# A change to a kernel

A Trainium2 kernel in Tile for eight cores. Each change is traced through the code before it is run; then its result is given, and at the end why.

## The inputs

From the reference program:

~~~python
D_MODEL = 2048
BATCH = 1
SEQ = 256
DEPTH = 1
GDN_HEADS = 8
GDN_HEAD_DIM = 128
GDN_WIDTH = GDN_HEADS * GDN_HEAD_DIM
CONV_WIDTH = 4
GDN_CHUNK = 64
MOBA_HEADS = 8
MOBA_HEAD_DIM = 128
MOBA_WIDTH = MOBA_HEADS * MOBA_HEAD_DIM
MOBA_BLOCK = 256
MOBA_TOPK = 3
MOBA_QCHUNK = 128
NORM_EPS = 1e-6
NEG_INF = -1e30
SPLITS = (3 * GDN_WIDTH, GDN_WIDTH, GDN_HEADS, GDN_HEADS, 3 * MOBA_WIDTH, MOBA_WIDTH, D_MODEL, D_MODEL)
IN_WIDTH = 3 * GDN_WIDTH + GDN_WIDTH + 2 * GDN_HEADS + 3 * MOBA_WIDTH + MOBA_WIDTH + 2 * D_MODEL
kernel_name = "hybrid_gdn_moba_gated_merge"
_drawn_inputs = setup_float32
def setup_float32(seed: int = 0) -> dict:
    key = jax.random.key(0)
    ks = jax.random.split(key, 12)
    f32 = jnp.float32
    x = jax.random.normal(ks[0], (BATCH, SEQ, D_MODEL), f32)
    pre_norm_w = 1.0 + 0.05 * jax.random.normal(ks[1], (DEPTH, D_MODEL), f32)
    w_in = jax.random.normal(ks[2], (DEPTH, D_MODEL, IN_WIDTH), f32) * (D_MODEL ** -0.5)
    conv_w = jax.random.normal(ks[3], (DEPTH, CONV_WIDTH, 3 * GDN_WIDTH), f32) * (CONV_WIDTH ** -0.5)
    a_log = jnp.log(jax.random.uniform(ks[4], (DEPTH, GDN_HEADS), f32, minval=1.0, maxval=16.0))
    dt = jnp.exp(jax.random.uniform(ks[5], (DEPTH, GDN_HEADS), f32, minval=np.log(1e-3), maxval=np.log(1e-1)))
    dt_bias = dt + jnp.log(-jnp.expm1(-dt))
    gdn_norm_w = 1.0 + 0.05 * jax.random.normal(ks[6], (DEPTH, GDN_HEAD_DIM), f32)
    w_branch_a = jax.random.normal(ks[7], (DEPTH, GDN_WIDTH, D_MODEL), f32) * (GDN_WIDTH ** -0.5)
    w_branch_b = jax.random.normal(ks[8], (DEPTH, MOBA_WIDTH, D_MODEL), f32) * (MOBA_WIDTH ** -0.5)
    w_out = jax.random.normal(ks[9], (DEPTH, D_MODEL, D_MODEL), f32) * (D_MODEL ** -0.5)
    post_norm_w = 1.0 + 0.05 * jax.random.normal(ks[10], (DEPTH, D_MODEL), f32)
    return {"x": x, "pre_norm_w": pre_norm_w, "w_in": w_in, "conv_w": conv_w, "a_log": a_log,
            "dt_bias": dt_bias, "gdn_norm_w": gdn_norm_w, "w_branch_a": w_branch_a,
            "w_branch_b": w_branch_b, "w_out": w_out, "post_norm_w": post_norm_w}
def setup_float32(seed=0):
    import zlib
    import numpy as np
    out = dict(_drawn_inputs(seed))
    spreads = {}
    factors = {}
    for name, (base, spread) in spreads.items():
        noise = np.random.default_rng([zlib.crc32(name.encode()), seed]).standard_normal(out[name].shape)
        drawn = base * np.exp(spread * noise) if base else spread * noise
        out[name] = __import__('jax').numpy.asarray(drawn.astype(out[name].dtype))
    for name, factor in factors.items():
        out[name] = (out[name] * factor).astype(out[name].dtype)
    return out
def setup_inputs():
    return {k: jnp.asarray(v).astype(jnp.bfloat16) for k, v in setup_float32(0).items()}
~~~

## The kernel

This version passes the check below. Parts that the changes do not touch are left out, as marked.

~~~python
# ... lines 1 to 10 stand in the diff
def input_shard_spec():
    return {
        "w_branch_a": (None, None, MESH),
        "w_branch_b": (None, None, MESH),
        "w_out": (None, None, MESH),
        "post_norm_w": (None, MESH),
# ... lines 17 to 79 stand in the diff
        nc.vector.memset(ones_b[:], 1.0)
        identf = T([128, 128], F32, "identf")
        nc.gpsimd.affine_select(out=identf[:], in_=ones_f[:], pattern=[[-1, 128]], compare_op=ALU.is_equal,
                                fill=0.0, base=0, channel_multiplier=1)
        identb = T([128, 128], BF, "identb")
        nc.vector.tensor_copy(identb[:], identf[:])
        tri_f = T([128, 128], F32, "tri_f")
        nc.gpsimd.affine_select(out=tri_f[:], in_=ones_f[:], pattern=[[1, 128]], compare_op=ALU.is_ge,
                                fill=0.0, base=0, channel_multiplier=-1)
        zb = T([128, 128], BF, "zb")
        nc.vector.memset(zb[:], 0.0)
        m_incl = T([128, 128], BF, "m_incl")
        nc.gpsimd.affine_select(out=m_incl[:], in_=zb[:], pattern=[[-1, 128]], compare_op=ALU.is_ge,
                                fill=NEG, base=0, channel_multiplier=1)
# ... lines 94 to 101 stand in the diff
                                    pattern=[[-b, 128 // b], [0, b]], compare_op=ALU.is_ge,
                                    fill=0.0, base=0, channel_multiplier=1)
            nc.gpsimd.affine_select(out=t[:].rearrange("p (n b) -> p n b", b=b),
                                    in_=t[:].rearrange("p (n b) -> p n b", b=b),
# ... lines 106 to 127 stand in the diff
        nc.tensor.matmul(ps_s[:], lhsT=ones_f[0:1, :], rhs=sc2f[:], start=True, stop=True)
        negA = T([128, 1], F32, "negA")
# ... lines 130 to 142 stand in the diff
        for c in range(4):
            for t in range(2):
                nc.scalar.activation(junk[:], xt[:, t, c * 512:(c + 1) * 512], ACTF.Square,
                                     accum_out=ssx[:, t, c:c + 1])
            pt = P([128, 4, 256], "tr", 2, f"pt{c}", BF)
            for k in range(4):
                for t in range(2):
# ... lines 150 to 156 stand in the diff
        nc.vector.tensor_scalar(ms[:], ssum[:], 1.0 / 2048, EPS, op0=ALU.mult, op1=ALU.add)
        rstd = T([128, 2], F32, "rstd")
        nc.gpsimd.tensor_tensor(rstd[:], ms[:], half_n[:], ALU.pow)
        ps_rb = P([128, 256], "m", 1, "ps_rb")
        for t in range(2):
            nc.tensor.matmul(ps_rb[:, t * 128:(t + 1) * 128], lhsT=rstd[:, t:t + 1].to_broadcast([128, 128]),
# ... lines 163 to 168 stand in the diff
                nc.tensor.matmul(p[:], lhsT=w[:, k, c0:c0 + 128], rhs=hT[:, k, :], start=(k == 0), stop=(k == 15))
            return p
        def proj_t(w, n, name, tag="pj", bufs=2):
            p = P([128, 2, n], tag, bufs, name)
            for t in range(2):
                for k in range(16):
                    nc.tensor.matmul(p[:, t, :], lhsT=hT[:, k, t * 128:(t + 1) * 128], rhs=w[:, k, 0:n],
                                     start=(k == 0), stop=(k == 15))
            return p
        ps_ba = proj_t(wba, 16, "ps_ba")
        ba = T([128, 2, 16], F32, "ba")
        for t in range(2):
            nc.vector.tensor_scalar(ba[:, t, :], ps_ba[:, t, :], rstd[:, t:t + 1], None, op0=ALU.mult)
        zg = T([128, 2], F32, "zg")
        nc.vector.tensor_scalar(zg[:], ba[:, :, bass.ds(pid_v + 8, 1)], dtb[:], None, op0=ALU.add)
        bcol = T([128, 2], F32, "bcol")
        nc.vector.tensor_copy(bcol[:], ba[:, :, bass.ds(pid_v, 1)])
        zabs = T([128, 2], F32, "zabs")
        nc.vector.scalar_tensor_tensor(zabs[:], zg[:], -1.0, zg[:], op0=ALU.mult, op1=ALU.min)
# ... lines 188 to 200 stand in the diff
        nc.tensor.matmul(ps_gc[:, 0:2], lhsT=tri_f[:], rhs=gcol[:], start=True, stop=True)
        nc.tensor.matmul(ps_gc[:, 2:4], lhsT=ones_f[:], rhs=gcol[:], start=True, stop=True)
        gc = T([128, 4], F32, "gc")
        nc.vector.tensor_copy(gc[:], ps_gc[:])
        ngc = T([128, 2], F32, "ngc")
        nc.vector.tensor_scalar(ngc[:], gc[:, 0:2], -1.0, None, op0=ALU.mult)
        eg1 = T([128, 1], F32, "eg1")
        nc.scalar.activation(eg1[:], gc[:, 1:2], ACTF.Exp)
        ekd = T([128, 1], F32, "ekd")
        nc.scalar.activation(ekd[:], gc[:, 0:1], ACTF.Exp, scale=-1.0, bias=gc[:, 2:3])
        dti = T([128, 2, 128], F32, "dti")
        dts = T([128, 2, 128], F32, "dts")
        for t in range(2):
            for m, o in ((m_str, dts), (m_incl, dti)):
                pd = P([128, 128], "g", 3, f"pd{t}")
                nc.tensor.matmul(pd[:], lhsT=gcol[:, t:t + 1].to_broadcast([128, 128]), rhs=tri_f[:],
                                 start=True, stop=False)
                nc.tensor.matmul(pd[:], lhsT=m[:], rhs=identb[:], start=False, stop=True)
                nc.scalar.activation(o[:, t, :], pd[:], ACTF.Exp, bias=ngc[:, t:t + 1])
        ps_eb = P([128, 128], "m", 1, "ps_eb")
# ... lines 221 to 240 stand in the diff
        for t in range(2):
            nc.tensor.matmul(ps_sk[:, t:t + 1], lhsT=sqk[:, t * 128:(t + 1) * 128], rhs=ones_b[:, 0:1],
                             start=True, stop=True)
        ssk = T([128, 2], F32, "ssk")
        nc.vector.tensor_scalar(ssk[:], ps_sk[:], 4 * EPS, None, op0=ALU.add)
        rk2 = T([128, 2], F32, "rk2")
        nc.vector.reciprocal(rk2[:], ssk[:])
        cc_ = T([128, 2], F32, "cc_")
# ... lines 249 to 356 stand in the diff
        for t in range(2):
            nc.tensor.matmul(ps_sq[:, t:t + 1], lhsT=sqq[:, t * 128:(t + 1) * 128], rhs=ones_b[:, 0:1],
                             start=True, stop=True)
        eq = T([128, 2], F32, "eq")
        nc.vector.tensor_scalar(eq[:], ps_sq[:], 4 * EPS, EPS * 128, op0=ALU.add, op1=ALU.mult)
        AT = T([128, 2, 128], BF, "AT")
        for t in range(2):
            pa = P([128, 128], "g", 3, f"pa{t}")
            nc.tensor.matmul(pa[:], lhsT=kT[:, t * 128:(t + 1) * 128], rhs=qT[:, t * 128:(t + 1) * 128],
                             start=True, stop=True)
# ... lines 367 to 405 stand in the diff
            po.append(p)
        mo_ = T([128, 2], F32, "mo_")
# ... lines 408 to 434 stand in the diff
            n = 128 * (t + 1)
            pq = P([128, n], "m", 1, f"pq{t}")
            for c in range(t + 1):
                nc.tensor.matmul(pq[:, c * 128:(c + 1) * 128], lhsT=mq[:, t * 128:(t + 1) * 128],
                                 rhs=mk[:, c * 128:(c + 1) * 128], start=True, stop=(c < t))
            nc.tensor.matmul(pq[:, t * 128:n], lhsT=identb[:], rhs=m_incl[:], start=False, stop=True)
            mx = T([128, 1], F32, f"mx{t}")
            nc.vector.reduce_max(mx[:], pq[:], axis=AX.X)
            nmx = T([128, 1], F32, f"nmx{t}")
            nc.vector.tensor_scalar(nmx[:], mx[:], -scale, None, op0=ALU.mult)
            pe = T([128, n], F32, f"pe{t}")
            sm = T([128, 1], F32, f"sm{t}")
            nc.scalar.activation(pe[:], pq[:], ACTF.Exp, bias=nmx[:], scale=scale, accum_out=sm[:])
# ... lines 448 to 451 left out
            pr.append(pb)
        ppt = P([128, 3, 128], "tr", 2, "ppt", BF)
        nc.tensor.transpose(ppt[:, 0, :], pr[0][:], identb[:])
        nc.tensor.transpose(ppt[:, 1, :], pr[1][:, 0:128], identb[:])
        nc.tensor.transpose(ppt[:, 2, :], pr[1][:, 128:256], identb[:])
        pts = T([128, 3, 128], BF, "pts")
        nc.scalar.copy(pts[:], ppt[:])
        pob = P([128, 256], "m", 1, "pob")
# ... lines 460 to 474 stand in the diff
        for nm, w in (("a", w_ga), ("b", w_gb)):
            for c in range(2):
                p = proj_c(w, f"pg_{nm}{c}", c0=c * 128)
                g = T([128, 256], F32, f"gg_{nm}{c}")
                nc.vector.tensor_tensor(g[:], p[:], rbc[:], ALU.mult)
# ... lines 480 to 549 stand in the diff
~~~

## The check

Each version is built for the chip and then run in the instruction-level simulator with its race detector on. The run must end, and the outputs must be finite and agree with the reference within bounds. A version can fail by a data race, a semaphore race, a deadlock, NaN or inf, wrong values, a read of memory that it has not written, or a refusal by the build. The simulator fills memory that was never written with NaN and refuses most reads of bytes that still belong to an earlier tile. Tile gives a tile its slot at its first write; tiles of one tag take their slots in the order in which the code first writes them, while other ready work may be reordered; a deadlock over slots is found when the kernel is built.

## Change 1, to the kernel above

~~~diff
--- before.py
+++ after.py
@@ -1,10 +1,19 @@
 from concourse import mybir
 import concourse.bass as bass
+from concourse.libnrt import (
+    TRN2_NUM_CORES_PER_NODE as NODE,
+    PhysicalAddress,
+    get_dma_mask_from_physical,
+    logical_to_physical_core_id,
+)
+from concourse.kernels.custom_comms.operand import DstId, remote_transfer
 ALU = mybir.AluOpType
 ACTF = mybir.ActivationFunctionType
 AX = mybir.AxisListType
 BF = mybir.dt.bfloat16
 F32 = mybir.dt.float32
+F16 = mybir.dt.float16
+SYNC = mybir.DependencyInfo(mybir.DependencyClass.Sync, mybir.DependencyReason.DATA)
 NEG = -1e30
 EPS = 1e-6
 MESH = ("core_a", "core_b", "hbm")
@@ -17,63 +26,98 @@
         "a_log": (None, MESH),
         "dt_bias": (None, MESH),
     }
+def pair_plan(node_id_4):
+    phys = [logical_to_physical_core_id(lg, node_id_4, trn_type="TRN2") for lg in range(NODE)]
+    out = {}
+    for lg, ps in enumerate(phys):
+        taken, writes = 0, []
+        for pd in phys[lg - lg % 2:lg - lg % 2 + 2]:
+            free = get_dma_mask_from_physical(ps, pd) & ~taken
+            mine = [e for e in range(16) if free >> e & 1][:8]
+            assert len(mine) == 8
+            m = sum(1 << e for e in mine)
+            taken |= m
+            writes.append((pd, m))
+        out[ps] = (lg % 2, writes)
+    return out
+def root_plan(node_id_4):
+    phys = [logical_to_physical_core_id(lg, node_id_4, trn_type="TRN2") for lg in range(NODE)]
+    out = {}
+    for lg, ps in enumerate(phys):
+        pd = phys[lg - lg % 8]
+        free = get_dma_mask_from_physical(ps, pd)
+        mine = [e for e in range(16) if free >> e & 1][:8]
+        assert len(mine) == 8
+        out[ps] = (lg % 8, pd, sum(1 << e for e in mine))
+    return out
 def kernel(tc, ins, outs):
     nc = tc.nc
     x = ins["x"][0]
     w_in = ins["w_in"][0].rearrange("(k p) c -> p k c", p=128)
     groups = [list(range(8))]
+    pairs = [pair_plan(i) for i in range(2)]
+    roots = [root_plan(i) for i in range(2)]
+    n_arms = NODE if pairs[0] == pairs[1] and roots[0] == roots[1] else 4 * NODE
     pid = nc.sync.partition_id()
     pid_v = nc.vector.partition_id()
     pid_p = nc.gpsimd.partition_id()
+    par = pid % 2
+    pc0 = (pid // 2) * 256
     with tc.sbuf_pool(name="sb", bufs=1) as sb, tc.psum_pool(name="ps", bufs=1) as ps:
         def T(shape, dt, name, **kw):
             return sb.tile(shape, dt, name=name, **kw)
         def P(shape, tag, bufs, name, dt=F32):
             return ps.tile(shape, dt, name=name, tag=tag, bufs=bufs)
+        def after(later, *earlier):
+            for e in earlier:
+                tc.add_manual_dep(later.ins, e.ins.name, SYNC, reason="DMA turn")
         nc.scalar.preload_act_table_set("natural_log_exp_and_others")
         xt = T([128, 2, 2048], BF, "xt")
         xr = x.rearrange("(t p) d -> p t d", p=128)
         for c in range(4):
             nc.sync.dma_start(out=xt[:, :, c * 512:(c + 1) * 512], in_=xr[:, :, c * 512:(c + 1) * 512])
-        rows = T([32, 128], BF, "rows")
-        nc.vector.memset(rows[:], 0.0)
-        nc.scalar.dma_start(out=rows[0:16, :], in_=ins["pre_norm_w"][0].rearrange("(k p) -> k p", p=128))
-        for s in range(3):
-            nc.gpsimd.dma_start(out=rows[16 + 4 * s:20 + 4 * s, :],
-                                in_=ins["conv_w"][0][:, bass.ds(pid_p * 128 + s * 1024, 128)])
+        prow = T([16, 128], BF, "prow")
+        nc.scalar.dma_start(out=prow[:], in_=ins["pre_norm_w"][0].rearrange("(k p) -> k p", p=128))
         sc2 = T([1, 2], BF, "sc2")
         nc.scalar.dma_start(out=sc2[:, 0:1], in_=ins["a_log"][:, :])
         nc.scalar.dma_start(out=sc2[:, 1:2], in_=ins["dt_bias"][:, :])
-        gnw = T([128, 128], BF, "gnw")
-        nc.scalar.dma_start(out=gnw[:], in_=ins["gdn_norm_w"][:, :].to_broadcast([128, 128]))
-        pnw = T([128, 256], BF, "pnw")
-        nc.scalar.dma_start(out=pnw[:], in_=ins["post_norm_w"][:, :].to_broadcast([128, 256]))
+        rows = T([16, 128], BF, "rows")
+        nc.vector.memset(rows[:], 0.0)
+        for s in range(3):
+            nc.gpsimd.dma_start(out=rows[4 * s:4 * s + 4, :],
+                                in_=ins["conv_w"][0][:, bass.ds(pid_p * 128 + s * 1024, 128)])
+        nc.gpsimd.dma_start(out=rows[12:13, :], in_=ins["gdn_norm_w"][:, :])
         wba = T([128, 16, 16], BF, "wba")
         nc.sync.dma_start(out=wba[:], in_=w_in[:, :, 4096:4112])
-        def load_w(base, n, name):
-            t = T([128, 16, n], BF, name)
-            for h in range(2):
-                nc.sync.dma_start(out=t[:, h * 8:(h + 1) * 8, :],
-                                  in_=w_in[:, h * 8:(h + 1) * 8, bass.ds(pid * n + base, n)])
-            return t
-        w_gk = load_w(1024, 128, "w_gk")
-        w_gv = load_w(2048, 128, "w_gv")
-        w_gq = load_w(0, 128, "w_gq")
-        w_gz = load_w(3072, 128, "w_gz")
-        w_mq = load_w(4112, 128, "w_mq")
-        w_mk = load_w(4112 + 1024, 128, "w_mk")
-        w_mv = load_w(4112 + 2048, 128, "w_mv")
-        w_mz = load_w(4112 + 3072, 128, "w_mz")
+        def load_w(col, name, parts=2):
+            t = T([128, 16, 256], BF, name)
+            n = 16 // parts
+            ds = [nc.sync.dma_start(out=t[:, h * n:(h + 1) * n, :], in_=w_in[:, h * n:(h + 1) * n, bass.ds(col, 256)])
+                  for h in range(parts)]
+            return t, ds
+        w1_, d1 = load_w(pc0 + 1024 + par * 1024, "w_1")
+        w2_, d2 = load_w(pc0 + par * 3072, "w_2")
+        w3_, d3 = load_w(pc0 + 4112 + par * 1024, "w_3")
+        w4_, d4 = load_w(pc0 + 4112 + 2048 + par * 1024, "w_4")
+        w_ga, dga = load_w(pid * 256 + 8208, "w_ga")
+        w_gb, dgb = load_w(pid * 256 + 8208 + 2048, "w_gb")
         wa = T([128, 8, 256], BF, "wa")
         nc.sync.dma_start(out=wa[:], in_=ins["w_branch_a"][0].rearrange("(h p) c -> p h c", p=128))
         wb = T([128, 8, 256], BF, "wb")
         nc.sync.dma_start(out=wb[:], in_=ins["w_branch_b"][0].rearrange("(h p) c -> p h c", p=128))
-        w_ga = load_w(8208, 256, "w_ga")
-        w_gb = load_w(8208 + 2048, 256, "w_gb")
+        pnw = T([128, 256], BF, "pnw")
+        nc.sync.dma_start(out=pnw[:], in_=ins["post_norm_w"][:, :].to_broadcast([128, 256]))
         wo = T([128, 16, 256], BF, "wo")
         wor = ins["w_out"][0].rearrange("(h p) c -> p h c", p=128)
         for h in range(4):
             nc.sync.dma_start(out=wo[:, h * 4:(h + 1) * 4, :], in_=wor[:, h * 4:(h + 1) * 4, :])
+        rec = [T([128, 2, 260], BF, f"rec{i}") for i in range(4)]
+        nc.vector.memset(rec[0][:, :, 0:4], 0.0)
+        nc.vector.memset(rec[1][:, :, 0:4], 0.0)
+        ev_a = T([128, 8, 256], BF, "ev_a")
+        ev_b = T([128, 8, 256], BF, "ev_b")
+        ev_m = [T([128, 8, 256], BF, f"ev_m{c}") for c in range(2)]
+        ev_y = [T([128, 8, 129], F32, f"ev_y{c}") for c in range(2)]
         ones_f = T([128, 128], F32, "ones_f")
         nc.vector.memset(ones_f[:], 1.0)
         ones_b = T([128, 128], BF, "ones_b")
@@ -94,8 +138,10 @@
         m_str = T([128, 128], BF, "m_str")
         nc.gpsimd.affine_select(out=m_str[:], in_=zb[:], pattern=[[-1, 128]], compare_op=ALU.is_gt,
                                 fill=NEG, base=0, channel_multiplier=1)
+        identh = T([128, 128], F16, "identh")
+        nc.vector.tensor_copy(identh[:], identf[:])
         bd = {}
-        for b in (16, 32, 64):
+        for b in (16,):
             t = T([128, 128], BF, f"bd{b}")
             nc.gpsimd.affine_select(out=t[:].rearrange("p (n b) -> p n b", b=b),
                                     in_=ones_b[:].rearrange("p (n b) -> p n b", b=b),
@@ -106,22 +152,16 @@
                                     pattern=[[b, 128 // b], [0, b]], compare_op=ALU.is_ge,
                                     fill=0.0, base=b - 1, channel_multiplier=-1)
             bd[b] = t
-        lev = {}
-        prev = bd[16]
-        for b in (32, 64, 128):
-            t = T([128, 128], BF, f"lev{b}")
-            nxt = bd[b] if b < 128 else ones_b
-            nc.gpsimd.tensor_tensor(t[:], nxt[:], prev[:], ALU.subtract)
-            lev[b] = t
-            prev = nxt
+        bdc = T([128, 128], BF, "bdc")
+        nc.gpsimd.tensor_tensor(bdc[:], ones_b[:], bd[16][:], ALU.subtract)
         half_p = T([128, 2], F32, "half_p")
         nc.vector.memset(half_p[:], 0.5)
         half_n = T([128, 2], F32, "half_n")
         nc.vector.memset(half_n[:], -0.5)
-        ps_r = P([128, 32], "tr", 2, "ps_r", BF)
-        nc.tensor.transpose(ps_r[:], rows[:], identb[0:32, 0:32])
-        cols = T([128, 32], F32, "cols")
-        nc.vector.tensor_copy(cols[:], ps_r[:])
+        ps_r = P([128, 16], "m", 1, "ps_r", BF)
+        nc.tensor.transpose(ps_r[:], prow[:], identb[0:16, 0:16])
+        pcol = T([128, 16], F32, "pcol")
+        nc.vector.tensor_copy(pcol[:], ps_r[:])
         sc2f = T([1, 2], F32, "sc2f")
         nc.vector.tensor_copy(sc2f[:], sc2[:])
         ps_s = P([128, 2], "m", 1, "ps_s")
@@ -130,13 +170,6 @@
         nc.scalar.activation(negA[:], ps_s[:, 0:1], ACTF.Exp)
         dtb = T([128, 1], F32, "dtb")
         nc.vector.tensor_copy(dtb[:], ps_s[:, 1:2])
-        diag = {}
-        for s in range(3):
-            for j in range(4):
-                t = T([128, 128], BF, f"dg{s}_{j}")
-                nc.gpsimd.tensor_scalar(t[:], identb[:], cols[:, 16 + 4 * s + j:17 + 4 * s + j], 1.0,
-                                        op0=ALU.mult, op1=ALU.mult)
-                diag[s, j] = t
         ssx = T([128, 2, 4], F32, "ssx")
         junk = T([128, 512], BF, "junk")
         hT = T([128, 16, 256], BF, "hT")
@@ -150,7 +183,7 @@
                     nc.tensor.transpose(pt[:, k, t * 128:(t + 1) * 128],
                                         xt[:, t, (4 * c + k) * 128:(4 * c + k + 1) * 128], identb[:])
             nc.vector.tensor_tensor(hT[:, 4 * c:4 * c + 4, :], pt[:],
-                                    cols[:, 4 * c:4 * c + 4].unsqueeze(2).to_broadcast([128, 4, 256]), ALU.mult)
+                                    pcol[:, 4 * c:4 * c + 4].unsqueeze(2).to_broadcast([128, 4, 256]), ALU.mult)
         ssum = T([128, 2], F32, "ssum")
         nc.vector.tensor_reduce(ssum[:], ssx[:], axis=AX.X, op=ALU.add)
         ms = T([128, 2], F32, "ms")
@@ -163,6 +196,17 @@
                              rhs=identf[:], start=True, stop=True)
         rbc = T([128, 256], F32, "rbc")
         nc.vector.tensor_copy(rbc[:], ps_rb[:])
+        ps_c = P([128, 16], "m", 1, "ps_c", BF)
+        nc.tensor.transpose(ps_c[:], rows[:], identb[0:16, 0:16])
+        ccol = T([128, 16], F32, "ccol")
+        nc.vector.tensor_copy(ccol[:], ps_c[:])
+        diag = {}
+        for s in (1, 2, 0):
+            for j in range(4):
+                t = T([128, 128], BF, f"dg{s}_{j}")
+                nc.gpsimd.tensor_scalar(t[:], identb[:], ccol[:, 4 * s + j:4 * s + j + 1], 1.0,
+                                        op0=ALU.mult, op1=ALU.mult)
+                diag[s, j] = t
         def proj_c(w, name, tag="pj", bufs=2, c0=0):
             p = P([128, 256], tag, bufs, name)
             for k in range(16):
@@ -188,13 +232,14 @@
         zexp = T([128, 2], F32, "zexp")
         nc.scalar.activation(zexp[:], zabs[:], ACTF.Exp)
         zln = T([128, 2], F32, "zln")
-        nc.scalar.activation(zln[:], zexp[:], ACTF.Ln, bias=1.0)
+        zln_i = nc.scalar.activation(zln[:], zexp[:], ACTF.Ln, bias=1.0)
         zsp = T([128, 2], F32, "zsp")
         nc.vector.scalar_tensor_tensor(zsp[:], zg[:], 0.0, zln[:], op0=ALU.max, op1=ALU.add)
         gcol = T([128, 2], F32, "gcol")
         nc.vector.tensor_scalar(gcol[:], zsp[:], negA[:], -1.0, op0=ALU.mult, op1=ALU.mult)
         tb = T([128, 2], F32, "tb")
-        nc.scalar.activation(tb[:], bcol[:], ACTF.Tanh, scale=0.5)
+        tb_i = nc.scalar.activation(tb[:], bcol[:], ACTF.Tanh, scale=0.5)
+        after(tb_i, zln_i)
         beta = T([128, 2], F32, "beta")
         nc.vector.tensor_scalar(beta[:], tb[:], 0.5, 0.5, op0=ALU.mult, op1=ALU.add)
         ps_gc = P([128, 4], "m", 1, "ps_gc")
@@ -221,20 +266,38 @@
         nc.tensor.matmul(ps_eb[:], lhsT=gcol[:, 1:2].to_broadcast([128, 128]), rhs=tri_f[:], start=True, stop=True)
         egb = T([128, 128], F32, "egb")
         nc.scalar.activation(egb[:], ps_eb[:], ACTF.Exp)
-        def conv_silu(w, s, name):
-            p = proj_c(w, f"pp_{name}")
-            xp = T([128, 259], BF, f"xp_{name}")
-            nc.vector.memset(xp[:, 0:3], 0.0)
-            nc.vector.tensor_tensor(xp[:, 3:259], p[:], rbc[:], ALU.mult)
+        cc_cm = tc.collective(replica_groups=groups, sems=10,
+                              shared_outs=[r[:] for r in (*rec, ev_a, ev_b, *ev_m, *ev_y)])
+        cc = cc_cm.__enter__()
+        def section(i, w):
+            s_ = T([128, 2, 256], BF, f"sec{i}")
+            for j in range(2):
+                p = proj_c(w, f"pp{i}{j}", c0=j * 128)
+                nc.vector.tensor_tensor(s_[:, j, :], p[:], rbc[:], ALU.mult)
+            for arm in tc.SwitchCoreId([mybir.EngineType.Pool], n=n_arms):
+                me, writes = pairs[arm.node_id_4 & 1][arm.pa.phys]
+                tr = []
+                for j, (dst, mask) in enumerate(writes):
+                    pa = PhysicalAddress.from_phys(dst)
+                    tr.append(remote_transfer(dst_ids=[DstId(rid=pa.rid, pnc=pa.pnc)], dma_engine_mask=mask,
+                                              remote_sem=cc.sems[i].sem, src=s_[:, j, :],
+                                              dst=rec[i][:, me, 4:260]))
+                cc.remote_dma_fused(tr)
+            cc.wait_inc(cc.sems[i], 16, acquire=[rec[i][:]])
+        def gather(i, dst, src):
+            inc = cc.remote_dma_broadcast_einops(dst[:], src[:], remote_sem=cc.sems[i], repeat="R p f -> S p R f")
+            cc.wait_inc(cc.sems[i], inc, acquire=[dst[:]])
+        def conv_silu(xp, s, name):
             pc = P([128, 256], "g", 3, f"pc_{name}")
             for j in range(4):
-                nc.tensor.matmul(pc[:], lhsT=diag[s, j][:], rhs=xp[:, j:j + 256], start=(j == 0), stop=(j == 3))
+                nc.tensor.matmul(pc[:], lhsT=diag[s, j][:], rhs=xp[:, 1 + j:257 + j], start=(j == 0), stop=(j == 3))
             th = T([128, 256], F32, f"th_{name}")
             nc.scalar.activation(th[:], pc[:], ACTF.Tanh, scale=0.5)
             o = T([128, 256], BF, f"cs_{name}")
-            nc.vector.scalar_tensor_tensor(o[:], th[:], 1.0, pc[:], op0=ALU.add, op1=ALU.mult)
-            return o
-        kT = conv_silu(w_gk, 1, "k")
+            i = nc.vector.scalar_tensor_tensor(o[:], th[:], 1.0, pc[:], op0=ALU.add, op1=ALU.mult)
+            return o, i
+        section(0, w1_)
+        kT, k_i = conv_silu(rec[0][:, 0, :], 1, "k")
         sqk = T([128, 256], BF, "sqk")
         nc.scalar.activation(sqk[:], kT[:], ACTF.Square)
         ps_sk = P([128, 2], "m", 1, "ps_sk")
@@ -249,108 +312,118 @@
         nc.vector.tensor_tensor(cc_[:], rk2[:], beta[:], ALU.mult)
         nk = T([128, 2], F32, "nk")
         nc.gpsimd.tensor_tensor(nk[:], ssk[:], half_p[:], ALU.pow)
-        LT = T([128, 2, 128], BF, "LT")
+        LT = T([128, 2, 128], F16, "LT")
         for t in range(2):
             pg = P([128, 128], "g", 3, f"pg{t}")
             nc.tensor.matmul(pg[:], lhsT=kT[:, t * 128:(t + 1) * 128], rhs=kT[:, t * 128:(t + 1) * 128],
                              start=True, stop=True)
             nc.vector.scalar_tensor_tensor(LT[:, t, :], pg[:], cc_[:, t:t + 1], dts[:, t, :],
                                            op0=ALU.mult, op1=ALU.mult)
+        def bc2(m):
+            return m[:].unsqueeze(1).to_broadcast([128, 2, 128])
+        pl = P([128, 2, 128], "g", 3, "pl", F16)
+        for t in range(2):
+            nc.tensor.transpose(pl[:, t, :], LT[:, t, :], identh[:])
+        p1T = T([128, 2, 128], F16, "p1T")
+        nc.vector.tensor_tensor(p1T[:], LT[:], bc2(bd[16]), ALU.mult)
+        p1 = T([128, 2, 128], F16, "p1")
+        nc.vector.tensor_tensor(p1[:], pl[:], bc2(bd[16]), ALU.mult)
+        tt0 = T([128, 2, 128], F16, "tt0")
+        nc.vector.tensor_tensor(tt0[:], bc2(identh), p1T[:], ALU.subtract)
+        nN = T([128, 2, 128], F16, "nN")
+        nc.vector.tensor_tensor(nN[:], pl[:], bc2(bdc), ALU.mult)
+        def ev_v(o, i, scale=None):
+            if scale is None:
+                nc.vector.tensor_copy(o, i)
+            else:
+                nc.vector.tensor_scalar(o, i, scale, None, op0=ALU.mult)
+        def ev_s(o, i, scale=None):
+            nc.scalar.activation(o, i, ACTF.Copy, scale=1.0 if scale is None else scale)
+        evs = [(ev_v, ev_s), (ev_s, ev_v)]
+        cur = [(p1[:, t, :], p1T[:, t, :]) for t in range(2)]
+        tt = [tt0[:, t, :] for t in range(2)]
+        for step in range(4):
+            nxt = list(cur)
+            for t in range(2):
+                a, aT = cur[t]
+                if step < 3:
+                    pp = P([128, 2, 128], "g", 3, f"pw{step}{t}")
+                    n = 2 if step < 2 else 1
+                    nc.tensor.matmul(pp[:, 0, :], lhsT=aT, rhs=a, start=True, stop=True)
+                    if n == 2:
+                        nc.tensor.matmul(pp[:, 1, :], lhsT=a, rhs=aT, start=True, stop=True)
+                    o = T([128, 2, 128], F16, f"po{step}{t}")
+                    evs[t][0](o[:, 0:n, :], pp[:, 0:n, :])
+                    nxt[t] = (o[:, 0, :], o[:, 1, :])
+            if step > 0:
+                for t in range(2):
+                    a, aT = cur[t]
+                    pp = P([128, 128], "g", 3, f"tw{step}{t}")
+                    nc.tensor.matmul(pp[:], lhsT=identh[:], rhs=tt[t], start=True, stop=False)
+                    nc.tensor.matmul(pp[:], lhsT=a, rhs=tt[t], start=False, stop=True)
+                    o = T([128, 128], F16, f"to{step}{t}")
+                    evs[t][1](o[:], pp[:])
+                    tt[t] = o[:]
+            cur = nxt
         pk = P([128, 2, 128], "tr", 2, "pk", BF)
         for t in range(2):
             nc.tensor.transpose(pk[:, t, :], kT[:, t * 128:(t + 1) * 128], identb[:])
         kd0 = T([128, 128], BF, "kd0")
         nc.vector.tensor_scalar(kd0[:], pk[:, 0, :], ekd[:], None, op0=ALU.mult)
-        kg1 = T([128, 128], BF, "kg1")
-        nc.vector.tensor_scalar(kg1[:], pk[:, 1, :], eg1[:], None, op0=ALU.mult)
-        Lm = T([128, 2, 128], BF, "Lm")
-        pl = P([128, 2, 128], "tr", 2, "pl", BF)
-        for t in range(2):
-            nc.tensor.transpose(pl[:, t, :], LT[:, t, :], identb[:])
-        nc.scalar.copy(Lm[:], pl[:])
-        def bc2(m):
-            return m[:].unsqueeze(1).to_broadcast([128, 2, 128])
-        p1 = T([128, 2, 128], BF, "p1")
-        nc.vector.tensor_tensor(p1[:], pl[:], bc2(bd[16]), ALU.mult)
-        p1T = T([128, 2, 128], BF, "p1T")
-        nc.vector.tensor_tensor(p1T[:], LT[:], bc2(bd[16]), ALU.mult)
-        nl = {}
-        for b in (32, 64, 128):
-            n = T([128, 2, 128], BF, f"nl{b}")
-            nc.gpsimd.tensor_tensor(n[:], Lm[:], bc2(lev[b]), ALU.mult)
-            nl[b] = n
-        Ti = T([128, 2, 128], BF, "ti0")
-        nc.vector.tensor_tensor(Ti[:], bc2(identb), p1[:], ALU.subtract)
-        TTi = T([128, 2, 128], BF, "tt0")
-        nc.vector.tensor_tensor(TTi[:], bc2(identb), p1T[:], ALU.subtract)
-        def evac(t, o, i, scale=None):
-            if t == 0:
-                if scale is None:
-                    nc.vector.tensor_copy(o, i)
-                else:
-                    nc.vector.tensor_scalar(o, i, scale, None, op0=ALU.mult)
-            else:
-                nc.scalar.activation(o, i, ACTF.Copy, scale=1.0 if scale is None else scale)
-        cur = [(p1[:, t, :], p1T[:, t, :]) for t in range(2)]
-        tcur = [(Ti[:, t, :], TTi[:, t, :]) for t in range(2)]
-        for step in range(4):
-            if step < 3:
-                nxt = []
-                for t in range(2):
-                    a, aT = cur[t]
-                    pp = P([128, 2, 128], "g", 3, f"pw{step}{t}")
-                    nc.tensor.matmul(pp[:, 0, :], lhsT=aT, rhs=a, start=True, stop=True)
-                    nc.tensor.matmul(pp[:, 1, :], lhsT=a, rhs=aT, start=True, stop=True)
-                    o = T([128, 2, 128], BF, f"po{step}{t}")
-                    evac(t, o[:], pp[:])
-                    nxt.append((o[:, 0, :], o[:, 1, :]))
-            if step > 0:
-                tn = []
-                for t in range(2):
-                    a, aT = cur[t]
-                    ti, tti = tcur[t]
-                    pp = P([128, 2, 128], "g", 3, f"tw{step}{t}")
-                    nc.tensor.matmul(pp[:, 0, :], lhsT=identb[:], rhs=ti, start=True, stop=False)
-                    nc.tensor.matmul(pp[:, 0, :], lhsT=aT, rhs=ti, start=False, stop=True)
-                    nc.tensor.matmul(pp[:, 1, :], lhsT=identb[:], rhs=tti, start=True, stop=False)
-                    nc.tensor.matmul(pp[:, 1, :], lhsT=a, rhs=tti, start=False, stop=True)
-                    o = T([128, 2, 128], BF, f"to{step}{t}")
-                    evac(t, o[:], pp[:])
-                    tn.append((o[:, 0, :], o[:, 1, :]))
-                tcur = tn
-            if step < 3:
-                cur = nxt
-        for b in (32, 64, 128):
-            tn = []
-            for t in range(2):
-                ti, tti = tcur[t]
-                pz = P([128, 128], "g", 3, f"pz{b}{t}")
-                nc.tensor.matmul(pz[:], lhsT=nl[b][:, t, :], rhs=tti, start=True, stop=True)
-                z = T([128, 128], BF, f"z{b}{t}")
-                evac(t, z[:], pz[:], -1.0)
-                pp = P([128, 2, 128], "g", 3, f"mw{b}{t}")
-                o = T([128, 2, 128], BF, f"mo{b}{t}")
-                nc.tensor.matmul(pp[:, 1, :], lhsT=identb[:], rhs=tti, start=True, stop=False)
-                nc.tensor.matmul(pp[:, 1, :], lhsT=ti, rhs=z[:], start=False, stop=True)
-                if b < 128:
-                    nc.tensor.matmul(pp[:, 0, :], lhsT=identb[:], rhs=ti, start=True, stop=False)
-                    nc.tensor.matmul(pp[:, 0, :], lhsT=z[:], rhs=ti, start=False, stop=True)
-                    evac(t, o[:], pp[:])
-                else:
-                    evac(t, o[:, 1, :], pp[:, 1, :])
-                tn.append((o[:, 0, :], o[:, 1, :]))
-            tcur = tn
-        TT = [tcur[0][1], tcur[1][1]]
-        vT = conv_silu(w_gv, 2, "v")
+        rhs = [T([128, 128], BF, "rhs0"), T([128, 256], BF, "rhs1")]
+        nc.vector.tensor_scalar(rhs[1][:, 128:256], pk[:, 1, :], eg1[:], None, op0=ALU.mult)
+        vT, _ = conv_silu(rec[0][:, 1, :], 2, "v")
         nkh = T([128, 2], F32, "nkh")
         nc.vector.tensor_scalar(nkh[:], nk[:], 0.5, None, op0=ALU.mult)
         pv = P([128, 2, 128], "tr", 2, "pv", BF)
-        vs = T([128, 2, 128], BF, "vs")
         for t in range(2):
             nc.tensor.transpose(pv[:, t, :], vT[:, t * 128:(t + 1) * 128], identb[:])
         for t in range(2):
-            nc.vector.tensor_scalar(vs[:, t, :], pv[:, t, :], nkh[:, t:t + 1], None, op0=ALU.mult)
-        qT = conv_silu(w_gq, 0, "q")
+            nc.vector.tensor_scalar(rhs[t][:, 0:128], pv[:, t, :], nkh[:, t:t + 1], None, op0=ALU.mult)
+        xs = []
+        ys = []
+        for t in range(2):
+            n = 128 * (t + 1)
+            px = P([128, 2, 128], "g", 3, f"px{t}")
+            nc.tensor.matmul(px[:, 0, :], lhsT=tt[t], rhs=nN[:, t, :], start=True, stop=True)
+            nc.tensor.matmul(px[:, 1, :], lhsT=nN[:, t, :], rhs=tt[t], start=True, stop=True)
+            xn = T([128, 2, 128], F16, f"xn{t}")
+            evs[t][0](xn[:], px[:], -1.0)
+            xs.append(xn)
+            py0 = P([128, n], "g", 3, f"py0{t}")
+            nc.tensor.matmul(py0[:], lhsT=tt[t], rhs=rhs[t][:], start=True, stop=True)
+            y0 = T([128, n], BF, f"y0{t}")
+            evs[t][1](y0[:], py0[:])
+            ys.append(y0)
+        def apply(name, t, mT, y, n, out_scale=None):
+            p = P([128, n], "g", 3, f"pa_{name}{t}")
+            nc.tensor.matmul(p[:], lhsT=identb[:], rhs=y[:], start=True, stop=False)
+            nc.tensor.matmul(p[:], lhsT=mT, rhs=y[:], start=False, stop=True)
+            o = T([128, n], BF, f"{name}{t}")
+            evs[t][1](o[:], p[:], out_scale)
+            return o
+        x2 = []
+        for t in range(2):
+            xn = xs[t]
+            p2 = P([128, 2, 128], "g", 3, f"p2{t}")
+            nc.tensor.matmul(p2[:, 0, :], lhsT=xn[:, 1, :], rhs=xn[:, 0, :], start=True, stop=True)
+            nc.tensor.matmul(p2[:, 1, :], lhsT=xn[:, 0, :], rhs=xn[:, 1, :], start=True, stop=True)
+            o = T([128, 2, 128], F16, f"x2{t}")
+            evs[t][0](o[:], p2[:])
+            x2.append(o)
+        ys = [apply("y1", t, xs[t][:, 1, :], ys[t], 128 * (t + 1)) for t in range(2)]
+        x4 = []
+        for t in range(2):
+            p4 = P([128, 128], "g", 3, f"p4{t}")
+            nc.tensor.matmul(p4[:], lhsT=x2[t][:, 0, :], rhs=x2[t][:, 1, :], start=True, stop=True)
+            o = T([128, 128], F16, f"x4{t}")
+            evs[t][0](o[:], p4[:])
+            x4.append(o)
+        ys = [apply("y2", t, x2[t][:, 1, :], ys[t], 128 * (t + 1)) for t in range(2)]
+        us = [apply("uu", t, x4[t][:], ys[t], 128 * (t + 1), cc_[:, t:t + 1]) for t in range(2)]
+        u0, uw1 = us
+        section(1, w2_)
+        qT, q_i = conv_silu(rec[1][:, 0, :], 0, "q")
         sqq = T([128, 256], BF, "sqq")
         nc.scalar.activation(sqq[:], qT[:], ACTF.Square)
         ps_sq = P([128, 2], "m", 1, "ps_sq")
@@ -367,39 +440,31 @@
             nc.vector.tensor_tensor(AT[:, t, :], pa[:], dti[:, t, :], ALU.mult)
         qg1 = T([128, 128], F32, "qg1")
         nc.gpsimd.tensor_tensor(qg1[:], qT[:, 128:256], egb[:], ALU.mult)
-        us = []
-        for t in range(2):
-            pu = P([128, 128], "g", 3, f"pu{t}")
-            nc.tensor.matmul(pu[:], lhsT=TT[t], rhs=vs[:, t, :], start=True, stop=True)
-            u = T([128, 128], BF, f"u{t}")
-            nc.vector.tensor_scalar(u[:], pu[:], cc_[:, t:t + 1], None, op0=ALU.mult)
-            us.append(u)
-        pw = P([128, 128], "g", 3, "pw")
-        nc.tensor.matmul(pw[:], lhsT=TT[1], rhs=kg1[:], start=True, stop=True)
-        w1 = T([128, 128], BF, "w1")
-        nc.scalar.activation(w1[:], pw[:], ACTF.Copy, scale=cc_[:, 1:2])
+        zc = rec[1][:, 1, 4:260]
+        tz = T([128, 256], F32, "tz")
+        nc.scalar.activation(tz[:], zc, ACTF.Tanh, scale=0.5)
+        gz = T([128, 256], F32, "gz")
+        nc.vector.scalar_tensor_tensor(gz[:], tz[:], 1.0, zc, op0=ALU.add, op1=ALU.mult)
+        gzb = T([128, 256], BF, "gzb")
+        nc.vector.tensor_scalar(gzb[:], gz[:], ccol[:, 12:13], 0.5, op0=ALU.mult, op1=ALU.mult)
+        pgz = P([128, 2, 128], "tr", 2, "pgz", BF)
+        for t in range(2):
+            nc.tensor.transpose(pgz[:, t, :], gzb[:, t * 128:(t + 1) * 128], identb[:])
+        gzt = T([128, 2, 128], BF, "gzt")
+        nc.vector.tensor_copy(gzt[:], pgz[:])
         pS = P([128, 128], "g", 3, "pS")
-        nc.tensor.matmul(pS[:], lhsT=kd0[:], rhs=us[0][:], start=True, stop=True)
+        nc.tensor.matmul(pS[:], lhsT=kd0[:], rhs=u0[:], start=True, stop=True)
         S1 = T([128, 128], BF, "S1")
         nc.vector.tensor_copy(S1[:], pS[:])
         pm = P([128, 128], "g", 3, "pm")
-        nc.tensor.matmul(pm[:], lhsT=w1[:], rhs=AT[:, 1, :], start=True, stop=True)
+        nc.tensor.matmul(pm[:], lhsT=uw1[:, 128:256], rhs=AT[:, 1, :], start=True, stop=True)
         pT1 = T([128, 128], BF, "pT1")
         nc.vector.tensor_tensor(pT1[:], qg1[:], pm[:], ALU.subtract)
-        pz_ = proj_t(w_gz, 128, "pgz")
-        hr = T([128, 2], F32, "hr")
-        nc.vector.tensor_scalar(hr[:], rstd[:], 0.5, None, op0=ALU.mult)
-        tz = T([128, 2, 128], F32, "tz")
-        gz = T([128, 2, 128], F32, "gz")
-        for t in range(2):
-            nc.scalar.activation(tz[:, t, :], pz_[:, t, :], ACTF.Tanh, scale=hr[:, t:t + 1])
-        nc.vector.scalar_tensor_tensor(gz[:], tz[:], 1.0, pz_[:], op0=ALU.add, op1=ALU.mult)
-        nc.gpsimd.tensor_tensor(gz[:], gz[:], gnw[:].unsqueeze(1).to_broadcast([128, 2, 128]), ALU.mult)
         ss_o = T([128, 2], F32, "ss_o")
         po = []
         for t in range(2):
             p = P([128, 128], "g", 3, f"po_{t}")
-            nc.tensor.matmul(p[:], lhsT=AT[:, t, :], rhs=us[t][:], start=True, stop=(t == 0))
+            nc.tensor.matmul(p[:], lhsT=AT[:, t, :], rhs=us[t][:, 0:128], start=True, stop=(t == 0))
             if t == 1:
                 nc.tensor.matmul(p[:], lhsT=pT1[:], rhs=S1[:], start=False, stop=True)
             nc.scalar.activation(junk[:, 0:128], p[:], ACTF.Square, accum_out=ss_o[:, t:t + 1])
@@ -408,27 +473,24 @@
         nc.vector.scalar_tensor_tensor(mo_[:], ss_o[:], 1.0 / 128, eq[:], op0=ALU.mult, op1=ALU.add)
         ro = T([128, 2], F32, "ro")
         nc.gpsimd.tensor_tensor(ro[:], mo_[:], half_n[:], ALU.pow)
-        ro2 = T([128, 2], F32, "ro2")
-        nc.vector.tensor_tensor(ro2[:], ro[:], hr[:], ALU.mult)
         oa = T([128, 2, 128], BF, "oa")
         for t in range(2):
-            nc.vector.scalar_tensor_tensor(oa[:, t, :], po[t][:], ro2[:, t:t + 1], gz[:, t, :],
+            nc.vector.scalar_tensor_tensor(oa[:, t, :], po[t][:], ro[:, t:t + 1], gzt[:, t, :],
                                            op0=ALU.mult, op1=ALU.mult)
         poT = P([128, 256], "tr", 2, "poT", BF)
         for t in range(2):
             nc.tensor.transpose(poT[:, t * 128:(t + 1) * 128], oa[:, t, :], identb[:])
         oaT = T([128, 256], BF, "oaT")
         nc.vector.tensor_copy(oaT[:], poT[:])
-        pmq = proj_c(w_mq, "pmq")
-        mq = T([128, 256], BF, "mq")
-        nc.vector.tensor_tensor(mq[:], pmq[:], rbc[:], ALU.mult)
-        pmk = proj_c(w_mk, "pmk")
-        mk = T([128, 256], BF, "mk")
-        nc.vector.tensor_tensor(mk[:], pmk[:], rbc[:], ALU.mult)
-        pmv = proj_t(w_mv, 128, "pmv")
+        section(2, w3_)
+        section(3, w4_)
+        mq = rec[2][:, 0, 4:260]
+        mk = rec[2][:, 1, 4:260]
+        pmv = P([128, 2, 128], "tr", 2, "pmv", BF)
+        for t in range(2):
+            nc.tensor.transpose(pmv[:, t, :], rec[3][:, 0, 4 + t * 128:132 + t * 128], identb[:])
         mv = T([128, 2, 128], BF, "mv")
-        for t in range(2):
-            nc.scalar.activation(mv[:, t, :], pmv[:, t, :], ACTF.Copy, scale=rstd[:, t:t + 1])
+        nc.scalar.copy(mv[:], pmv[:])
         scale = 128 ** -0.5
         pr = []
         for t in range(2):
@@ -460,15 +522,13 @@
         nc.tensor.matmul(pob[:, 0:128], lhsT=mv[:, 0, :], rhs=pts[:, 0, :], start=True, stop=True)
         nc.tensor.matmul(pob[:, 128:256], lhsT=mv[:, 0, :], rhs=pts[:, 1, :], start=True, stop=False)
         nc.tensor.matmul(pob[:, 128:256], lhsT=mv[:, 1, :], rhs=pts[:, 2, :], start=False, stop=True)
-        pmz = proj_c(w_mz, "pmz")
-        mz = T([128, 256], F32, "mz")
-        nc.vector.tensor_tensor(mz[:], pmz[:], rbc[:], ALU.mult)
+        mz = rec[3][:, 1, 4:260]
         tmz = T([128, 256], F32, "tmz")
-        nc.scalar.activation(tmz[:], mz[:], ACTF.Tanh, scale=0.5)
+        nc.scalar.activation(tmz[:], mz, ACTF.Tanh, scale=0.5)
         tmz2 = T([128, 256], F32, "tmz2")
         nc.vector.tensor_scalar(tmz2[:], tmz[:], 0.5, 0.5, op0=ALU.mult, op1=ALU.add)
         sz = T([128, 256], F32, "sz")
-        nc.gpsimd.tensor_tensor(sz[:], tmz2[:], mz[:], ALU.mult)
+        nc.gpsimd.tensor_tensor(sz[:], tmz2[:], mz, ALU.mult)
         obT = T([128, 256], BF, "obT")
         nc.vector.tensor_tensor(obT[:], pob[:], sz[:], ALU.mult)
         tg = {}
@@ -480,70 +540,68 @@
                 t_ = T([128, 256], F32, f"tg_{nm}{c}")
                 nc.scalar.activation(t_[:], g[:], ACTF.Tanh, scale=0.5)
                 tg[nm, c] = t_
-        ev_a = T([128, 8, 256], BF, "ev_a")
-        ev_b = T([128, 8, 256], BF, "ev_b")
-        ev_m = [T([128, 8, 256], BF, f"ev_m{c}") for c in range(2)]
-        ev_y = [T([128, 8, 129], F32, f"ev_y{c}") for c in range(2)]
-        with tc.collective(replica_groups=groups, sems=6,
-                           shared_outs=[ev_a[:], ev_b[:], ev_m[0][:], ev_m[1][:], ev_y[0][:], ev_y[1][:]]) as cc:
-            def gather(i, dst, src):
-                inc = cc.remote_dma_broadcast_einops(dst[:], src[:], remote_sem=cc.sems[i],
-                                                     repeat="R p f -> S p R f")
-                cc.wait_inc(cc.sems[i], inc, acquire=[dst[:]])
-            gather(0, ev_b, obT)
-            gather(1, ev_a, oaT)
-            fb = []
+        gather(4, ev_b, obT)
+        gather(5, ev_a, oaT)
+        fb = []
+        for c in range(2):
+            pu_ = P([128, 256], "pj", 2, f"pub{c}")
+            for h in range(8):
+                nc.tensor.matmul(pu_[:], lhsT=wb[:, h, c * 128:(c + 1) * 128], rhs=ev_b[:, h, :],
+                                 start=(h == 0), stop=(h == 7))
+            f = T([128, 256], F32, f"fb{c}")
+            nc.vector.scalar_tensor_tensor(f[:], tg["b", c][:], 1.0, pu_[:], op0=ALU.add, op1=ALU.mult)
+            fb.append(f)
+        for c in range(2):
+            pu_ = P([128, 256], "pj", 2, f"pua{c}")
+            for h in range(8):
+                nc.tensor.matmul(pu_[:], lhsT=wa[:, h, c * 128:(c + 1) * 128], rhs=ev_a[:, h, :],
+                                 start=(h == 0), stop=(h == 7))
+            f = T([128, 256], F32, f"fa{c}")
+            nc.vector.scalar_tensor_tensor(f[:], tg["a", c][:], 1.0, pu_[:], op0=ALU.add, op1=ALU.mult)
+            mT = T([128, 256], BF, f"mT{c}")
+            nc.vector.tensor_tensor(mT[:], f[:], fb[c][:], ALU.add)
+            gather(6 + c, ev_m[c], mT)
+        for t in range(2):
+            py = P([128, 256], "pj", 2, f"py{t}")
+            n = 0
             for c in range(2):
-                pu_ = P([128, 256], "pj", 2, f"pub{c}")
-                for h in range(8):
-                    nc.tensor.matmul(pu_[:], lhsT=wb[:, h, c * 128:(c + 1) * 128], rhs=ev_b[:, h, :],
-                                     start=(h == 0), stop=(h == 7))
-                f = T([128, 256], F32, f"fb{c}")
-                nc.vector.scalar_tensor_tensor(f[:], tg["b", c][:], 1.0, pu_[:], op0=ALU.add, op1=ALU.mult)
-                fb.append(f)
-            for c in range(2):
-                pu_ = P([128, 256], "pj", 2, f"pua{c}")
-                for h in range(8):
-                    nc.tensor.matmul(pu_[:], lhsT=wa[:, h, c * 128:(c + 1) * 128], rhs=ev_a[:, h, :],
-                                     start=(h == 0), stop=(h == 7))
-                f = T([128, 256], F32, f"fa{c}")
-                nc.vector.scalar_tensor_tensor(f[:], tg["a", c][:], 1.0, pu_[:], op0=ALU.add, op1=ALU.mult)
-                mT = T([128, 256], BF, f"mT{c}")
-                nc.vector.tensor_tensor(mT[:], f[:], fb[c][:], ALU.add)
-                gather(2 + c, ev_m[c], mT)
-            for t in range(2):
-                py = P([128, 256], "pj", 2, f"py{t}")
-                n = 0
-                for c in range(2):
-                    for r in range(8):
-                        nc.tensor.matmul(py[:], lhsT=ev_m[c][:, r, t * 128:(t + 1) * 128], rhs=wo[:, 2 * r + c, :],
-                                         start=(n == 0), stop=(n == 15))
-                        n += 1
-                yb = T([128, 129], F32, f"yb{t}")
-                nc.scalar.activation(junk[:, 0:256], py[:], ACTF.Square, accum_out=yb[:, 128:129])
-                nc.vector.tensor_tensor(yb[:, 0:128].bitcast(BF), py[:], pnw[:], ALU.mult)
-                gather(4 + t, ev_y[t], yb)
-            out_r = outs[0][0].rearrange("(t p) d -> p t d", p=128)
-            for t in range(2):
-                sy = T([128, 1], F32, f"sy{t}")
-                nc.vector.tensor_reduce(sy[:], ev_y[t][:, :, 128:129].rearrange("p a b -> p (a b)"),
-                                        axis=AX.X, op=ALU.add)
-                my = T([128, 1], F32, f"my{t}")
-                nc.vector.tensor_scalar(my[:], sy[:], 1.0 / 2048, 4 * EPS, op0=ALU.mult, op1=ALU.add)
-                ry = T([128, 1], F32, f"ry{t}")
-                nc.gpsimd.tensor_tensor(ry[:], my[:], half_n[:, 0:1], ALU.pow)
-                dgy = T([128, 128], BF, f"dgy{t}")
-                nc.vector.tensor_scalar(dgy[:], identb[:], ry[:], None, op0=ALU.mult)
-                ot = T([128, 2048], BF, f"ot{t}")
-                for c in range(4):
-                    tag = ("g", 3) if c % 2 == 0 else ("tr", 2)
-                    pf = P([128, 512], tag[0], tag[1], f"pf{t}{c}")
-                    nc.tensor.matmul(pf[:], lhsT=identb[:], rhs=xt[:, t, c * 512:(c + 1) * 512],
-                                     start=True, stop=False)
-                    nc.tensor.matmul(pf[:].rearrange("p (a b) -> p a b", a=2), lhsT=dgy[:],
-                                     rhs=ev_y[t][:, 2 * c:2 * c + 2, 0:128].bitcast(BF), start=False, stop=True)
-                    if c % 2 == 0:
-                        nc.vector.tensor_copy(ot[:, c * 512:(c + 1) * 512], pf[:])
-                    else:
-                        nc.scalar.copy(ot[:, c * 512:(c + 1) * 512], pf[:])
-                nc.sync.dma_start(out=out_r[:, t, :], in_=ot[:])
+                for r in range(8):
+                    nc.tensor.matmul(py[:], lhsT=ev_m[c][:, r, t * 128:(t + 1) * 128], rhs=wo[:, 2 * r + c, :],
+                                     start=(n == 0), stop=(n == 15))
+                    n += 1
+            yb = T([128, 129], F32, f"yb{t}")
+            nc.scalar.activation(junk[:, 0:256], py[:], ACTF.Square, accum_out=yb[:, 128:129])
+            nc.vector.tensor_tensor(yb[:, 0:128].bitcast(BF), py[:], pnw[:], ALU.mult)
+            for arm in tc.SwitchCoreId([mybir.EngineType.Pool], n=n_arms):
+                me, dst, mask = roots[arm.node_id_4 & 1][arm.pa.phys]
+                pa = PhysicalAddress.from_phys(dst)
+                cc.remote_dma_fused([remote_transfer(
+                    dst_ids=[DstId(rid=pa.rid, pnc=pa.pnc)], dma_engine_mask=mask, remote_sem=cc.sems[8 + t].sem,
+                    src=yb[:], dst=ev_y[t][:, me, :])])
+                if me == 0:
+                    cc.wait_inc(cc.sems[8 + t], 64, acquire=[ev_y[t][:]])
+        out_r = outs[0][0].rearrange("(t p) d -> p t d", p=128)
+        for t in range(2):
+            sy = T([128, 1], F32, f"sy{t}")
+            nc.vector.tensor_reduce(sy[:], ev_y[t][:, :, 128:129].rearrange("p a b -> p (a b)"),
+                                    axis=AX.X, op=ALU.add)
+            my = T([128, 1], F32, f"my{t}")
+            nc.vector.tensor_scalar(my[:], sy[:], 1.0 / 2048, 4 * EPS, op0=ALU.mult, op1=ALU.add)
+            ry = T([128, 1], F32, f"ry{t}")
+            nc.gpsimd.tensor_tensor(ry[:], my[:], half_n[:, 0:1], ALU.pow)
+            dgy = T([128, 128], BF, f"dgy{t}")
+            nc.vector.tensor_scalar(dgy[:], identb[:], ry[:], None, op0=ALU.mult)
+            ot = T([128, 2048], BF, f"ot{t}")
+            for c in range(4):
+                tag = ("g", 3) if c % 2 == 0 else ("tr", 2)
+                pf = P([128, 512], tag[0], tag[1], f"pf{t}{c}")
+                nc.tensor.matmul(pf[:], lhsT=identb[:], rhs=xt[:, t, c * 512:(c + 1) * 512],
+                                 start=True, stop=False)
+                nc.tensor.matmul(pf[:].rearrange("p (a b) -> p a b", a=2), lhsT=dgy[:],
+                                 rhs=ev_y[t][:, 2 * c:2 * c + 2, 0:128].bitcast(BF), start=False, stop=True)
+                if c % 2 == 0:
+                    nc.vector.tensor_copy(ot[:, c * 512:(c + 1) * 512], pf[:])
+                else:
+                    nc.scalar.copy(ot[:, c * 512:(c + 1) * 512], pf[:])
+            nc.sync.dma_start(out=out_r[:, t, :], in_=ot[:])
+        cc_cm.__exit__(None, None, None)
~~~

### Trace

1. The hunks in order.
 - Imports add `remote_transfer`, `DstId`, `PhysicalAddress`, F16 and SYNC.
 - `pair_plan` and `root_plan` are host tables of masks and destinations.
 - Loads: `prow` and `rows` are split. The weights become four pair tiles `w_1`..`w_4` of [128,16,256]. `rec`, `ev_*` and the pads are allocated early.
 - Constants: `identh` and `bdc` come in; `lev` goes out.
 - `diag` is built later, from `ccol`.
 - `tb_i` is ordered after `zln_i`.
 - The collective opens early with 10 semaphores and `section(i, w)`.
 - The triangular inverse becomes F16 with three applied factors.
 - `gz` becomes channel-major; `mq`, `mk`, `mv` and `mz` come from `rec`.
 - The y exchange goes from an all-core gather to sends to one root, sems 8 and 9.

2. Are the columns sent to the right owner? Take pid 5: par 1, pc0 = 512. `w_1` starts at 512+1024+1024 = 2560, the v columns of heads 4 and 5. Its slice j goes to `writes[j]`, logical core 4+j, into `rec[0][:, 1, 4:260]`. Pid 4 sends k from 1536 into index 0. `w_2` gives q at 512 and z at 3584; `w_3` gives 4112+512 and 5136+512 (mq, mk); `w_4` gives mv and mz. The later reads `rec[0][:, 0, :]` as k, `[:, 1, :]` as v, `rec[1]` as q and z, `rec[2]` as mq and mk, and `rec[3]` as mv and mz agree. The largest start, pid 7 in `w_4`, is 768+6160+1024 = 7952, and 7952+256 = 8208 stays in the section.

3. Do the convolution reads touch unwritten bytes? j=0 reads 1:257, j=1 2:258, j=3 4:260. Columns 1..3 are zeroed by `nc.vector.memset(rec[0][:, :, 0:4], 0.0)` and its twin on `rec[1]`; 4:260 arrive from both pair members. `rec[2]` and `rec[3]` are read from column 4 on, so their missing pads do not matter.

4. Does the pair wait count right? `mine` takes eight engines per destination, and `taken` makes the two masks disjoint. Each receiver hears two senders of eight engines, its own send included. That is 16 at one increment per engine, as in `cc.wait_inc(cc.sems[i], 16, acquire=[rec[i][:]])`. Each of sems 0..3 serves one exchange, so no later send can fill an earlier wait. Each Pool sends before it waits; both members run sections 0..3 in one order. No pair cycle is seen. The arrival handshake for `shared_outs` lies in the builder and is not printed.

5. Small rows. `rows` has 16 rows: conv at 0..11, gdn norm at 12, zero at 13..15. `ccol[:, 4*s+j]` gives 0..11, and `ccol[:, 12:13]` scales `gzb` per channel. `prow` is filled whole. Then `gzb` = (tanh(z/2)+1)·z·w·0.5 on an already normalised z, so dropping `hr` from `ro2` is matched by `rbc` in `section`.

6. Is the F16 inverse the same matrix? With p1 the 16-block diagonal of L, tt starts as I − p1ᵀ. Step 1 multiplies by I + (p1²)ᵀ, step 2 by p1⁴, step 3 by p1⁸; p1¹⁶ is zero. At step 2, n is 1 and `o[:, 1, :]` stays unwritten; step 3 reads only `a`, so that half is never read. Then xn[0] = −A⁻¹N = X and xn[1] = Xᵀ; `p2` gives X² and its transpose; `p4` gives (X⁴)ᵀ. `apply` forms (I+X⁴)(I+X²)(I+X)A⁻¹·rhs. Eight blocks make X⁸ zero. Correct.

7. Are the operands legal? `pl` is F16 from F16 input, and the Trainium skill's PSUM page says that transposes write the input dtype uncast. GpSimd ops here read SBUF only. `py0` pairs an F16 stationary with a BF16 moving operand; the Trainium skill does not say that this is refused. Both are two-byte types, and the risk stays small but open.

8. PSUM tags: tr 2, m 1, pj 2, g 3, eight banks. The `g` tiles of each loop trip are evacuated inside it: `px0`, `py00`, `px1`, `py01` each have a reader at once. `po_0` and `po_1` hold two until `oa`, with no other `g` tile first written between. `pl` is last read by `nN`, before `pw00`. No slot cycle appears. In SBUF four 8 KiB weights replace eight of 4 KiB, so growth is small.

9. The value heads: `uw1[:, 128:256]` is T·kg1 scaled by `cc_`, the old `w1`; `us[t][:, 0:128]` is u. `mv` is transposed from normalised v, the old product with rstd. These agree.

10. Now the y exchange. `pd = phys[lg - lg % 8]` names one destination for all eight cores of a group: logical core 0. Core 0 sends to itself at index 0, core 3 at index 3, core 7 at index 7, each with eight engines, so core 0 reaches 64. Its arm has `if me == 0: cc.wait_inc(cc.sems[8 + t], 64, acquire=[ev_y[t][:]])`. The root count closes, and the reads after it are ordered behind the arm.

11. What do cores 1..7 hold in `ev_y`? Search the writers. The allocation `ev_y = [T([128, 8, 129], F32, ...)]` has no memset. The old `gather(4 + t, ev_y[t], yb)`, which broadcast to every core, is removed. Every `remote_transfer` has the single `dst` of the root. So on core 3 no instruction or peer writes `ev_y[0]` or `ev_y[1]`, and no wait applies.

12. Is the tail restricted to the root? `out_r = outs[0][0]...` and the following loop stand outside any arm, so every core runs `nc.vector.tensor_reduce(sy[:], ev_y[t][:, :, 128:129]...)`. On core 3 all eight values per partition are unwritten and read as NaN. Then `my`, `ry` and `dgy` are NaN, and the matmul with `ev_y[t][:, 2 * c:2 * c + 2, 0:128]` carries it to `ot` and that core's output. Nothing masks it. The printed lines do not show whether only the first core's output is compared. Even so, the read itself is among the faults listed for the check, on seven of eight cores.

13. Weighing. The pair exchange, the inverse and the slots trace clean; the mixed F16/BF16 matmul is a minor doubt. The deciding access is the first read of `ev_y[0]` on a non-root core, whose writer was taken away; it occurs on every schedule and precedes the NaN outputs. The forecast is a read of never-written memory. A pass remains possible if only the root's result and reads are judged, where the 64-count wait closes the same access.

Verdict before the run: it reads memory that it has not written, or goes out of bounds (chance of passing: 40 in 100).

### Result

The version read memory that it had not written, or went out of bounds.

~~~text
concourse.bass_interp.WorkerFailure: Worker process crashed during simulation: 2 (exit code 1), 3 (exit code 1), 4 (exit code 1), 5 (exit code 1), 6 (exit code 1), 7 (exit code 1), 8 (exit code 1)
Worker 2 raised RuntimeError: Attempt to read data for sbuf tensor ev_y0_164 (id: 29) accessed memory that's uninitialized
(The other workers' errors are in this exception's `raised`, and on stderr.)
~~~

## Trying a fix

Steps 11 and 12 found this fault. Worker 2 names `ev_y0_164`, the tile `ev_y[0]`; workers 2 to 8 are the seven non-root cores. As every core reads it for its own `outs[0]`, every core needs all eight `yb` slices, which `gather` supplies.

~~~diff
--- before.py
+++ after.py
@@ -573,12 +573,5 @@
             nc.scalar.activation(junk[:, 0:256], py[:], ACTF.Square, accum_out=yb[:, 128:129])
             nc.vector.tensor_tensor(yb[:, 0:128].bitcast(BF), py[:], pnw[:], ALU.mult)
-            for arm in tc.SwitchCoreId([mybir.EngineType.Pool], n=n_arms):
-                me, dst, mask = roots[arm.node_id_4 & 1][arm.pa.phys]
-                pa = PhysicalAddress.from_phys(dst)
-                cc.remote_dma_fused([remote_transfer(
-                    dst_ids=[DstId(rid=pa.rid, pnc=pa.pnc)], dma_engine_mask=mask, remote_sem=cc.sems[8 + t].sem,
-                    src=yb[:], dst=ev_y[t][:, me, :])])
-                if me == 0:
-                    cc.wait_inc(cc.sems[8 + t], 64, acquire=[ev_y[t][:]])
+            gather(8 + t, ev_y[t], yb)
         out_r = outs[0][0].rearrange("(t p) d -> p t d", p=128)
         for t in range(2):
~~~

Each core now receives eight slices in `ev_y[t]` and its tail reads wait for the declared count. Semaphores 8 and 9 keep one exchange each, and both tiles are already in `shared_outs`; no tile is added. The pair sends, the early collective and the F16 inverse remain. The stopped run may have hidden a race in the pair sends or a value error in the inverse, but the earlier sections traced clean, so a pass is likely. Chance of passing: 84 in 100.

The patched version passed the check.

The run confirms that build, slots, detector and bounds accept the patched version; it was not run on a chip. The patch cures the fault, since every core's `ev_y[t]` now has writers. It gives up one part of the change, the send to a single root. `roots` is left serving only the choice of `n_arms`, so `root_plan` and that comparison could go. Whether the check needs the other seven outputs stays open.

## Why change 1 failed

A wait is met by a count, and a count brings no data. The tail's reads stand after the join, so on all eight cores they wait for the largest total over the arms, 64. On a non-root core the join pads the count, and the wait is met over bytes that nobody sent.

Here the simulator refuses the read of memory never written, which the check lists among the faults. Before the change, `gather(4 + t, ev_y[t], yb)` gave each core both the bytes and the count for them.

On a chip (not run) the root's bytes all arrive. The others would use leftover SBUF contents and spoil only their own outputs.

The trace in hindsight. The forecast was right. Steps 10 to 12 decided it: one destination, no writer of `ev_y` elsewhere, and a tail that every core runs.

Step 4 is false in "Each Pool sends before it waits": `cc.wait_inc` here executes nothing; this core's later reads and writes of `rec[i]` wait. Its 2 × 8 = 16 stands.

Step 11 is false in "no wait applies": a reader after the join waits for 64, padded on cores 1 to 7. It is also false in "Every `remote_transfer` has the single `dst` of the root": those in `section` go to the two pair members. Neither of them writes `ev_y`, so its conclusion holds.

Step 12's NaN chain was not reached; the first read was refused. Its doubt about which output is compared stays open, because the patched version gives all eight cores their data.

The patched version settles the F16/BF16 matmul of step 7 and the slots of step 8 for build and simulator. The handshake in step 4 rested on unprinted builder code.

To carry over. When a broadcast to all cores becomes a send to one root, list every later read of the receive buffer that still runs on the other cores and find its writer there; a wait count padded at an arm's join does not show that data arrived.
